# A change to a kernel

A Trainium2 kernel in raw Bass. Each change is traced through the code before it is run; then its result is given, and at the end why.

## The inputs

From the reference program:

~~~python
D_MODEL = 1024
BATCH = 1
SEQ = 256
DEPTH = 2
N_META = 16
BLOCK = 128
PAD = BLOCK - N_META
MLA_HEADS = 8
MLA_NOPE = 64
MLA_ROPE = 32
MLA_QK = MLA_NOPE + MLA_ROPE
MLA_V = 64
Q_LORA = 384
KV_LORA = 256
ROPE_BASE = 10000.0
FOX_HEADS = 8
FOX_DIM = 64
CONV_WIDTH = 3
D_FF = 4 * D_MODEL
EPS = 1e-6
NEG = -1e30
N_EVEN = (DEPTH + 1) // 2
N_ODD = DEPTH // 2
ATTN_SPLITS = (Q_LORA, KV_LORA, MLA_ROPE, FOX_HEADS * FOX_DIM, FOX_HEADS * FOX_DIM, FOX_HEADS * FOX_DIM, FOX_HEADS)
ATTN_IN = Q_LORA + KV_LORA + MLA_ROPE + 3 * FOX_HEADS * FOX_DIM + FOX_HEADS
MIX_OUT = MLA_HEADS * MLA_V + FOX_HEADS * FOX_DIM
N_MIXERS = 2
N_A = (DEPTH + 1) // 2
N_B = DEPTH // 2
CHUNK = 128
A_WIDTH = 2 * D_MODEL
A_GROUPS = 8
A_GDIM = A_WIDTH // A_GROUPS
B_WIDTH = 3 * D_MODEL // 2
B_HEADS = 6
B_HDIM = B_WIDTH // B_HEADS
B_CONV = 4
LRU_C = 8.0
D_FF_2 = 3 * D_MODEL
FFN_CONV = 3
_drawn_inputs = setup_inputs
def setup_inputs(seed=0):
    out = dict(first_inputs(seed))
    for name, value in second_inputs(seed + 1).items():
        if name != "x":
            out[name + "_2"] = value
    return out
def setup_inputs(seed=0):
    import zlib
    import numpy as np
    out = dict(_drawn_inputs(seed))
    spreads = {}
    factors = {'g_mix': 3.1,
     'g_mlp': 2.843,
     'g_cq': 8.0,
     'g_ckv': 8.0,
     'g_q_mla': 8.0,
     'g_k_mla': 8.0,
     'g_q_fox': 8.0,
     'g_k_fox': 8.0,
     'b_forget': 63.408,
     'a_v_gain_2': 55.352,
     'b_conv_b_2': 200.0,
     'b_b_a_2': 200.0,
     'b_b_x_2': 200.0,
     'f_conv_b_2': 55.832,
     'norm_mix_2': 7.354,
     'norm_ffn_2': 8.0,
     'a_b_s_2': 8.0,
     'b_w_a_2': 64.0,
     'b_w_x_2': 47.528,
     'b_lambda_2': 51.944,
     'b_w_in_2': 8.0,
     'b_conv_w_2': 8.0,
     'b_w_out_2': 8.0}
    for name, (base, spread) in spreads.items():
        noise = np.random.default_rng([zlib.crc32(name.encode()), seed]).standard_normal(out[name].shape)
        drawn = base * np.exp(spread * noise) if base else spread * noise
        out[name] = __import__('jax').numpy.asarray(drawn.astype(out[name].dtype))
    for name, factor in factors.items():
        out[name] = (out[name] * factor).astype(out[name].dtype)
    return out
~~~

## The kernel

This version passes the check below. Parts that the changes do not touch are left out, as marked.

~~~python
from contextlib import ExitStack
import numpy as np
import concourse.bass as bass
from concourse import mybir
F32 = mybir.dt.float32
F32R = mybir.dt.float32r
ACT = mybir.ActivationFunctionType
ALU = mybir.AluOpType
AX = mybir.AxisListType
P = 128
D = 1024
SEQ = 256
# ... lines 13 to 19 left out
NOPE, ROPE, QK, DV = 64, 32, 96, 64
# ... lines 21 to 25 left out
NA = 2 * D // P
NB = 3 * D // 2 // P
# ... lines 28 to 33 left out
PHASES = [
# ... lines 35 to 38 left out
    ("b_in", 32, 8, 24), ("b_out", 16, 6, 8),
    ("f1_up", 48, 8, 48), ("f1_down", 32, 6, 8),
]
B_ORDER = [("x", 0), ("x", 1), ("x", 2), ("x", 3), ("x", 4), ("x", 5), ("r", 0), ("x", 6), ("x", 7), ("r", 1),
           ("x", 8), ("x", 9), ("r", 2), ("x", 10), ("x", 11), ("r", 3), ("g", 0), ("g", 1), ("g", 2), ("r", 4),
           ("g", 3), ("r", 5)] + [("g", i) for i in range(4, NB)]
B_AT = {unit: k for k, unit in enumerate(B_ORDER)}
B_R3, B_R5 = B_AT["r", 3], B_AT["r", 5]
# ... lines 47 to 61 stand in the diff
    def __init__(self, n, units, blocks, tiles, unit0, tile0):
        self.name, self.units, self.blocks, self.tiles = n, units, blocks, tiles
        self.unit0, self.tile0 = unit0, tile0
        self.bodies = units // UB
        self.next = None
        self.shift = 2 if n in ("b_out", "f1_up", "f1_down") else 0
# ... lines 68 to 77 left out
def param_columns():
    sizes = [("g_mix0", 8), ("g_mlp0", 8), ("g_mix1", 8), ("g_mlp1", 8), ("norm_mix0", 8), ("norm_ffn0", 8),
# ... lines 80 to 82 left out
             ("v_gain", NA), ("b_conv_w", 4 * NB), ("b_conv_b", NB), ("b_b_a", NB), ("b_b_x", NB),
             ("lam", NB), ("f_conv_w0", 3 * 2 * NH2), ("f_conv_b0", 2 * NH2), ("f_conv_w1", 3 * 2 * NH2),
# ... lines 85 to 90 left out
NORM_GAIN = ["g_mix0", "g_mlp0", "g_mix1", "g_mlp1", "norm_mix0", "norm_ffn0", "norm_mix1", "norm_ffn1",
# ... lines 92 to 103 left out
def program(nc, x_in, w8, w6, params_in, consts_in, rows_in, pad_in, ws_in, bs_in, out):
# ... lines 105 to 107 left out
    with ctx:
        def sem(name):
            return ctx.enter_context(nc.semaphore(name))
        def keep(name, shape, dt=F32):
            return ctx.enter_context(nc.sbuf_tensor(name, shape, dt))
        raw = keep("raw", [P, RAW, 2 * UB * P])
        whi = keep("whi", [P, HLR, UB * P], F32R)
        wlo = keep("wlo", [P, HLR, UB * P], F32R)
        h = keep("h", [P, KT, T0])
        with ExitStack() as a:
            early = a.enter_context(nc.sbuf_tensor("early", [P, 2 * KT, T0], F32))
        xhi = keep("xhi", [P, KT, T0], F32R)
        xlo = keep("xlo", [P, KT, T0], F32R)
        params = keep("params", [P, npar])
        consts = keep("consts", [P, NCONST])
        rstd = keep("rstd", [P, T0])
        root = keep("root", [P, T0])
        ssum = keep("ssum", [P, T0])
# ... lines 126 to 132 stand in the diff
            chi = part("chi", [P, KT, T0], F32R)
            clo = part("clo", [P, KT, T0], F32R)
            q_mla = part("q_mla", [P, HEADS, T0])
            k_mla = part("k_mla", [P, HEADS, T0])
            q_fox = part("q_fox", [P, HEADS, T0])
            k_fox = part("k_fox", [P, HEADS, T0])
# ... lines 139 to 160 left out
        with ExitStack() as a:
            hhi2 = a.enter_context(nc.sbuf_tensor("hhi2", [P, NH2, SEQ], F32R))
            hlo2 = a.enter_context(nc.sbuf_tensor("hlo2", [P, NH2, SEQ], F32R))
            act2 = a.enter_context(nc.sbuf_tensor("act2", [P, 2, SEQ], F32))
            work1 = a.enter_context(nc.sbuf_tensor("work1", [P, NA, SEQ], F32))
            work2 = a.enter_context(nc.sbuf_tensor("work2", [P, NA * SEQ], F32))
            ws = a.enter_context(nc.sbuf_tensor("ws", [P, GROUPS * P], F32))
            bs = a.enter_context(nc.sbuf_tensor("bs", [P, GROUPS, P], F32))
            work3 = a.enter_context(nc.sbuf_tensor("work3", [P, NB * SEQ], F32))
# ... lines 170 to 186 left out
        v_a, v_atok = work1, work2[:, :].rearrange("p (c n) -> p c n", c=2)
        ws_s = work3[:, 0:2 * GROUPS * P].rearrange("p (c n) -> p c n", c=2)
        xb = work2[:, 0:NB * SEQ].rearrange("p (t n) -> p t n", t=NB)
        decay = work3[:, :].rearrange("p (t n) -> p t n", t=NB)
        def h_gate(t):
            if t < 4:
                return work1[:, NB + t, :]
            if t < 8:
                return work2[:, (NB + t - 4) * SEQ:(NB + t - 3) * SEQ]
            return ws[:, (t - 8) * SEQ:(t - 7) * SEQ]
        def h_gates(t, n):
            if t < 4:
                return work1[:, NB + t:NB + t + n, :]
            if t < 8:
                flat = work2[:, (NB + t - 4) * SEQ:(NB + t - 4 + n) * SEQ]
# ... lines 202 to 207 stand in the diff
        ps = ctx.enter_context(nc.psum_tensor("ps", [P, 8, 512], F32))
        ident = consts[:, K_IDENT:K_IDENT + P]
        mask = consts[:, K_MASK:K_MASK + P]
        ones = consts[:, K_ONES:K_ONES + P]
        cos4, sin4 = consts[:, K_COS:K_COS + T0], consts[:, K_SIN:K_SIN + T0]
        def par(name, i=0, n=1, rows=slice(0, P)):
            a, _ = pcol[name]
            if isinstance(i, int):
                return params[rows, a + i:a + i + n]
            return params[rows, bass.ds(i + a, n)]
# ... lines 218 to 225 left out
        tile_free = sem("tile_free")
# ... lines 227 to 235 left out
        uhi_done = sem("uhi_done")
        ulo_done = sem("ulo_done")
        gate_free = sem("gate_free")
# ... lines 239 to 241 left out
        def s(name):
            if name not in S:
                S[name] = sem(name)
            return S[name]
        b_tiles = [(kind, f, i) for kind, f in B_ORDER for i in range(4 if kind == "r" else 1)]
# ... lines 247 to 250 left out
        def ahead_b(eng, fn, k):
            n = k + LA - len(B_ORDER)
            if n < 0:
                ahead(eng, fn, ph["b_in"], k // UB, k % UB, False)
# ... lines 255 to 257 left out
        b_in = ph["b_in"]
        first_slots = [b_in.unit0 + 27, b_in.unit0 + 28, b_in.unit0 + 29, b_in.unit0 + b_in.units]
        hid0, at = {}, 0
        for name, n in (("mlp0_up", NH1), ("conv_in", KT), ("mlp1_up", NH1), ("a_u", NA), ("f0_up", NH2),
                        ("b_x", NB), ("b_in", NB), ("f1_up", NH2)):
            hid0[name] = at
            at += n
        made = {"mlp0_down": hid0["mlp0_up"], "conv_out": hid0["conv_in"], "mlp1_down": hid0["mlp1_up"],
                "a_out": hid0["a_u"], "f0_down": hid0["f0_up"], "b_out": hid0["b_in"], "f1_down": hid0["f1_up"]}
# ... lines 267 to 299 left out
        def split_lo(dve, rnd, j, blocks, shift=0, free=None):
            slot, col, n, w = (j // 2) % RAW, (j % 2) * blocks * P, blocks * P, (j + shift) % HLR
            dve.wait_ge(whi_done, rnd * UB + (j + 1))
            nc.vector.tensor_tensor(wlo[:, w, 0:n], raw[:, slot, col:col + n], whi[:, w, 0:n].bitcast(F32),
                                    ALU.subtract).then_inc(wlo_done, 3 if free == first_slots[0] else 1)
# ... lines 305 to 318 left out
        EARLY = ("attn_in", "mlp0_up", "conv_in", "mlp1_up", "a_v", "f0_up", "b_in", "f1_up")
# ... lines 320 to 333 left out
        def pe_wide(pe, p, c0, t, segs, src, made_by, norm=None, after_attention=False):
# ... lines 335 to 337 left out
            def body(it, first):
                rnd = it + p.unit0 // UB
                for j in range(UB):
                    seg, jt = j % segs, j // segs
                    bank = jt % ring + (4 - ring)
                    if seg == 0 and not (after_attention and jt < 4):
                        pe.wait_ge(tile_free, it * per + (p.tile0 + jt - ring + 1))
# ... lines 345 to 347 left out
                    rhs = [x_rhs(seg * p.blocks + b, c0, t, *src) for b in range(p.blocks)]
# ... lines 349 to 366 left out
        def act_root(act, n, c0, t, p=None):
# ... lines 368 to 370 left out
            nc.scalar.activation(root[:, c0:c0 + t], ps[:, 4, 0:t], ACT.Sqrt, scale=1.0 / D,
                                 bias=par("eps")).then_inc(root_done, 1)
# ... lines 373 to 383 left out
        def act_gained(act, n, kt, c0, t):
            nc.scalar.activation(xhi[:, kt, c0:c0 + t], h[:, kt, c0:c0 + t], ACT.Identity,
                                 scale=par(NORM_GAIN[n], kt)).then_inc(xhi_done, 1)
        def dve_xlo(dve, n, kt, c0, t):
            dve.wait_ge(xhi_done, kt + (8 * n + 1))
            nc.vector.scalar_tensor_tensor(out=xlo[:, kt, c0:c0 + t], in0=h[:, kt, c0:c0 + t],
                                           scalar=par(NORM_GAIN[n], kt), in1=xhi[:, kt, c0:c0 + t].bitcast(F32),
                                           op0=ALU.mult, op1=ALU.subtract).then_inc(xlo_done, 1)
        def act_square(act, n, kt, slot, c0, t):
            if not isinstance(kt, int) or 8 * n + kt >= 2:
                act.wait_ge(ssum_done, kt + (9 * n))
            nc.scalar.activation(sq[:, slot, 0:t], h[:, kt, c0:c0 + t], ACT.Square).then_inc(sq_done, 1)
        def act_xhi(act, n, kt, slot, c0, t):
            act.wait_ge(xg_done, kt + (8 * n + 1))
            nc.scalar.activation(xhi[:, kt, c0:c0 + t], xg[:, slot, 0:t], ACT.Copy).then_inc(xhi_done, 1)
# ... lines 399 to 402 left out
        def pool_xlo(pool, n, kt, slot, c0, t):
            pool.wait_ge(xhi_done, kt + (8 * n + 1))
            nc.gpsimd.tensor_tensor(xlo[:, kt, c0:c0 + t], xg[:, slot, 0:t],
                                    xhi[:, kt, c0:c0 + t].bitcast(F32), ALU.subtract).then_inc(xlo_done, 1)
        def pool_ssum(pool, n, kt, slot, c0, t):
            pool.wait_ge(sq_done, kt + (8 * n + 1))
            pool.wait_ge(ssum_done, kt + (9 * n + 1))
            nc.gpsimd.tensor_tensor(ssum[:, c0:c0 + t], ssum[:, c0:c0 + t], sq[:, slot, 0:t],
                                    ALU.add).then_inc(ssum_done, 1)
        def dve_residual(dve, p, segs, n, c0, t):
            per = UB // segs
            ring = 4 if per >= 4 else 2
            def body(it, last):
                for j in range(UB):
                    if j % segs != segs - 1:
                        ahead(dve, split_lo, p, it, j, last)
                    if j % segs == segs - 1:
# ... lines 420 to 423 left out
                        nc.vector.tensor_tensor(hh, ps[:, jt % ring + (4 - ring), 0:t], hh,
                                                ALU.add).then_inc(tile_free, 1)
# ... lines 426 to 516 left out
        def act_ffn_up(act, p, layer):
# ... lines 518 to 525 left out
            def body(it, last):
                for j in range(UB):
# ... lines 528 to 532 left out
                    nc.scalar.activation(cb[:, j % 4, :], tmp[:, j % 2, 0:SEQ], ACT.Identity,
                                         scale=par(f"f_conv_w{layer}", it * (3 * UB) + 3 * j + 2),
                                         bias=par(f"f_conv_b{layer}", k)).then_inc(conv, 1)
# ... lines 536 to 564 left out
        def dve_log_sigmoid(dve, z, e, t1, t2, res, done, exp_asked, exp_done):
            ops = [
                lambda: nc.vector.tensor_scalar(t1, e, 2.0, None, ALU.add),
                lambda: nc.vector.reciprocal(t1, t1),
                lambda: nc.vector.tensor_tensor(e, e, t1, ALU.mult),
                lambda: nc.vector.tensor_tensor(t1, e, e, ALU.mult),
                lambda: nc.vector.tensor_scalar(t2, t1, ATANH[0], None, ALU.mult)]
            ops += [
                lambda c=c: nc.vector.scalar_tensor_tensor(out=t2, in0=t2, scalar=c, in1=t1, op0=ALU.add, op1=ALU.mult)
                for c in ATANH[1:]]
            ops += [
                lambda: nc.vector.scalar_tensor_tensor(out=t2, in0=t2, scalar=1.0, in1=e, op0=ALU.add, op1=ALU.mult),
                lambda: nc.vector.tensor_scalar(t1, z, 0.0, None, ALU.min),
                lambda: nc.vector.scalar_tensor_tensor(out=res, in0=t2, scalar=-2.0, in1=t1, op0=ALU.mult,
                                                       op1=ALU.add)]
            nc.vector.scalar_tensor_tensor(out=t1, in0=z, scalar=-1.0, in1=z, op0=ALU.mult,
                                           op1=ALU.min).then_inc(done, 1)
            dve.wait_ge(done, 1)
            nc.vector.tensor_copy(e, t1).then_inc(exp_asked, 1)
            yield
            dve.wait_ge(exp_done, 1)
            for k, op in enumerate(ops):
                op().then_inc(done, 1)
                dve.wait_ge(done, k + 2)
                if k % 3 == 2:
                    yield
# ... lines 591 to 662 left out
        def _(sp):
# ... lines 664 to 709 left out
        def _(pe):
# ... lines 711 to 884 left out
            def scores(j):
# ... lines 886 to 895 left out
                if kind == "d":
                    _, k, rows, _, _ = heads[i * HEADS]
# ... lines 898 to 908 left out
                q, k, rows, _, hd = heads[i]
# ... lines 910 to 950 left out
            def values(i):
                _, _, _, w, hd = heads[i]
# ... lines 953 to 1083 left out
            for part in range(2):
                for kt in range(KT):
# ... lines 1086 to 1091 left out
                    if kt == 0:
                        def need(b, first=hid0["b_in"] + 6 * part):
                            pe.wait_ge(ulo_done, first + b + 1)
# ... lines 1095 to 1103 left out
            nc.tensor.matmul(ps[:, 4, 0:SEQ], ones, sq[:, 1, 0:SEQ], start=False, stop=True).then_inc(stat_done, 1)
        @block.vector
        def _(dve):
# ... lines 1107 to 1112 left out
            def first_xlo(kt):
# ... lines 1114 to 1117 left out
                nc.vector.scalar_tensor_tensor(out=xlo[:, kt, :], in0=h[:, kt, :], scalar=par(NORM_GAIN[0], kt),
                                               in1=xhi[:, kt, :].bitcast(F32), op0=ALU.mult,
                                               op1=ALU.subtract).then_inc(xlo_done, 1)
# ... lines 1121 to 1143 left out
            def inverse_lo(n):
                dve.wait_ge(n_hi, n + 1)
                nc.vector.tensor_tensor(inv[32:40, n % 2, :], rms[:, n % 2, :], inv[0:HEADS, n % 2, :].bitcast(F32),
                                        ALU.subtract).then_inc(n_lo, 1)
# ... lines 1148 to 1155 left out
            def k_normed(i, o):
# ... lines 1157 to 1160 left out
                nc.vector.scalar_tensor_tensor(out=k_mla[0:64, 2 * i + o, :], in0=k_pair[HALF[o], i, :],
                                               scalar=par("g_k_nope", rows=HALF[o]), in1=ps[HALF[o], bank, 0:T0],
# ... lines 1163 to 1166 left out
            def query_scale():
# ... lines 1168 to 1177 left out
                nc.vector.tensor_reduce(q_d[0:META, 0:1], q_diag[0:META, :], AX.X, ALU.add).then_inc(c, 1)
# ... lines 1179 to 1206 left out
            def low(i):
# ... lines 1208 to 1210 left out
                nc.vector.tensor_tensor(clo[rows, t, C1:T0], ps[rows, 4 + i % 2, 0:T1],
                                        chi[rows, t, C1:T0].bitcast(F32), ALU.subtract).then_inc(olo_done, 1)
# ... lines 1213 to 1233 left out
            for t in range(N_TL):
# ... lines 1235 to 1239 left out
                src = ps[:, tile_bank(t), 0:T0]
# ... lines 1241 to 1255 left out
                if t == TL_PE:
                    nc.vector.tensor_tensor(logit, src[0:8, :], rstd[0:8, :], ALU.mult).then_inc(s("logit"), 1)
                    nc.vector.tensor_tensor(k_pe[64:128, :], src[64:128, :], rstd[64:128, :],
                                            ALU.mult).then_inc(tile_free, 1)
                elif TL_FV <= t < TL_CKV:
                    nc.vector.tensor_tensor(v_fm[:, 1, t - TL_FV, :], src, rstd[:, :], ALU.mult).then_inc(tile_free, 1)
                elif TL_CKV <= t < TL_KN:
                    kt = 3 + t - TL_CKV if t < TL_CQ else t - TL_CQ
                    g = par("g_ckv", kt - 3) if t < TL_CQ else par("g_cq", kt)
                    dve.wait_ge(c_sq, t - TL_CKV + 1)
                    nc.vector.scalar_tensor_tensor(out=clo[:, kt, :], in0=src, scalar=g,
                                                   in1=chi[:, kt, :].bitcast(F32), op0=ALU.mult,
                                                   op1=ALU.subtract).then_inc(c_lo, 1)
                elif TL_V <= t < TL_Q:
                    if t == TL_V:
                        dve.wait_ge(c_rstd, 1)
                    nc.vector.tensor_tensor(v_fm[:, 0, t - TL_V, :], src, kv_rstd, ALU.mult).then_inc(tile_free, 1)
                elif t >= TL_Q and t in dve_tiles:
# ... lines 1274 to 1276 left out
                    if Q_KIND[x] == "nope":
                        for o in range(2):
                            ins = nc.vector.tensor_scalar(q_mla[0:64, 2 * Q_AT[x] + o, :], src[HALF[o], :],
                                                          par("g_q_nope", rows=HALF[o]), None, ALU.mult)
                            ins.then_inc(tile_free if o else s("half_tile"), 1)
                    elif Q_KIND[x] == "rope":
                        nc.vector.scalar_tensor_tensor(out=q_rope[:, Q_AT[x], :], in0=src, scalar=par("g_q_rope"),
                                                       in1=cos4, op0=ALU.mult, op1=ALU.mult).then_inc(tile_free, 1)
                    else:
                        nc.vector.scalar_tensor_tensor(out=q_swap[:, Q_AT[x], :], in0=src, scalar=par("g_q_swap"),
                                                       in1=sin4, op0=ALU.mult, op1=ALU.mult).then_inc(tile_free, 1)
                if t == TL_PE:
                    c = s("fg_step")
                    dve.wait_ge(s("logit"), 1)
                    nc.vector.tensor_scalar(logit, logit, par("b_forget", rows=slice(0, 8)), None,
                                            ALU.add).then_inc(s("logit"), 1)
# ... lines 1293 to 1297 left out
                if t == 7:
                    dve.wait_ge(s("fg_exp"), 1)
                    nc.vector.tensor_scalar(f_t1, e_z, 2.0, None, ALU.add).then_inc(c, 1)
# ... lines 1301 to 1304 left out
                if t == 14:
                    dve.wait_ge(fg_log, 1)
                    nc.vector.tensor_tensor_scan(f_t2, ones[0:8, 0:1].broadcast_to([8, T0]), f_log,
                                                 0.0, ALU.mult, ALU.add).then_inc(fg_sum, 1)
                if t == 16:
                    dve.wait_ge(c_root, 1)
                    nc.vector.reciprocal(kv_rstd, kv_root).then_inc(c_rstd, 1)
                if t == 28:
                    inverse_lo(2)
            for st in range(4, NIT + 4):
                step(st)
# ... lines 1316 to 1325 stand in the diff
            dve_residual(dve, ph["mlp0_down"], 4, 2, C1, T1)
            dve_rstd(dve, 2, C1, T1, ph["conv_in"])
            p = ph["conv_in"]
            for k in range(3 * UB):
                ahead(dve, split_lo, p, k // UB, k % UB, k // UB == 2)
                j, part_ = k // 3, k % 3
                dve.wait_ge(unit_done, p.unit0 + k + 1)
                g, y, x, c = gate_c[:, j, :], conv_y[:, j, :], tmp[:, part_ % 2, 0:T1], s("conv_step")
                nc.vector.tensor_tensor(x if part_ else g, ps[:, k % 4, 0:T1], rstd[:, C1:T0],
                                        ALU.mult).then_inc(tile_free, 1)
                if part_ == 0:
                    continue
                dve.wait_ge(tile_free, p.tile0 + k + 1)
                if part_ == 1:
                    nc.vector.tensor_tensor(g, x, g, ALU.mult).then_inc(c, 1)
                    dve.wait_ge(c, 4 * j + 1)
                    nc.vector.tensor_scalar(y, g[:, 0:SEQ], par("conv_w", 3 * j), None, ALU.mult).then_inc(c, 1)
                    for tap in (1, 2):
                        dve.wait_ge(c, 4 * j + 1 + tap)
                        nc.vector.scalar_tensor_tensor(out=y, in0=g[:, tap:tap + SEQ],
                                                       scalar=par("conv_w", 3 * j + tap), in1=y,
                                                       op0=ALU.mult, op1=ALU.add).then_inc(c, 1)
                else:
                    dve.wait_ge(c, 4 * j + 4)
                    dve.wait_ge(ulo_done, hid0["conv_in"] + j - 1)
# ... lines 1351 to 1356 left out
            def scaled(p, ready):
                def body(it, last):
                    for j in range(UB):
# ... lines 1360 to 1363 left out
                        nc.vector.tensor_tensor(tmp[:, j % 2, 0:SEQ], ps[:, j % 4, 0:SEQ], rstd[:, META:T0],
                                                ALU.mult).then_inc(tile_free, 1)
# ... lines 1366 to 1381 left out
            for f in range(NA):
                dve.wait_ge(s("sv_ps"), f + 1)
                b3 = bs[:, f // 2, :].unsqueeze(1).broadcast_to([P, 2, P])
                nc.vector.scalar_tensor_tensor(
                    out=v_a[:, f, :].rearrange("p (c n) -> p c n", c=2),
                    in0=ps[:, 4 + f % 4, 0:SEQ].rearrange("p (c n) -> p c n", c=2),
                    scalar=par("v_gain", f), in1=b3, op0=ALU.mult, op1=ALU.add).then_inc(s("sv_done"), 1)
# ... lines 1389 to 1393 left out
            dve_rstd(dve, 6, META, SEQ, ph["b_in"])
            p = ph["b_in"]
            dve.wait_ge(s("lam_done"), 1)
            c = s("b_conv_step")
            def taps(f):
                x, y = tmp[:, f % 2, 0:SEQ], xb[:, f, :]
                dve.wait_ge(s("b_tap3"), f + 1)
                for tap in (2, 1, 0):
                    o = 3 - tap
                    if o > 1:
                        dve.wait_ge(c, 2 * f + o - 1)
                    ins = nc.vector.scalar_tensor_tensor(out=y[:, o:SEQ], in0=x[:, 0:SEQ - o],
                                                         scalar=par("b_conv_w", 4 * f + tap), in1=y[:, o:SEQ],
# ... lines 1407 to 1414 stand in the diff
                    if kind == "x" and f >= 2:
                        dve.wait_ge(u_done, hid0["b_x"] + f - 1)
                    o = tmp[:, f % 2, 0:SEQ] if kind == "x" else h_gate(f)
                    nc.vector.tensor_tensor(o, ps[:, b_bank(kind, f), 0:SEQ], rstd[:, META:T0],
                                            ALU.mult).then_inc(tile_free, 1)
                if pending is not None:
                    taps(pending)
                pending = f if kind == "x" else None
# ... lines 1423 to 1444 stand in the diff
                    nc.vector.tensor_tensor(xb[:, m:m + 2, :], xb[:, m:m + 2, :], work1[:, m:m + 2, :],
                                            ALU.mult).then_inc(s("b_term"), 2)
                for m in B_SCAN.get(k, ()):
                    dve.wait_ge(s("b_term"), m + 1)
                    nc.vector.tensor_tensor_scan(work1[:, m, :], decay[:, m, :], xb[:, m, :], 0.0, ALU.mult,
                                                 ALU.add).then_inc(s("b_scan"), 1)
                if k in B_MULT:
                    m = B_MULT[k]
                    dve.wait_ge(s("b_scan"), m + 2)
# ... lines 1454 to 1464 stand in the diff
                hh = h[:, kt, META:T0]
                nc.vector.tensor_tensor(hh, ps[:, b_out_bank[kt], 0:SEQ], hh, ALU.add).then_inc(tile_free, 1)
                ahead(dve, split_lo, q, 1, kt, True)
                dve_xlo(dve, 7, kt, META, SEQ)
            dve_rstd(dve, 7, META, SEQ, ph["f1_up"])
# ... lines 1470 to 1472 left out
            for kt in range(KT):
                hh = h[:, kt, META:T0]
                nc.vector.scalar_tensor_tensor(out=hh, in0=hh, scalar=par("norm_final", kt), in1=rstd[:, META:T0],
                                               op0=ALU.mult, op1=ALU.mult).then_inc(out_ready, 1)
        @block.scalar
        def _(act):
# ... lines 1479 to 1482 left out
            nc.scalar.activation(four[:, 0:1], chi[:, 0, 0:1].bitcast(F32), ACT.Sqrt).then_inc(s("sqrt_ready"), 1)
            act.wait_ge(small_in, 16)
            def first_xhi(kt):
                act.wait_ge(x_loaded[kt // 2], 16)
                nc.scalar.activation(xhi[:, kt, :], h[:, kt, :], ACT.Identity,
                                     scale=par(NORM_GAIN[0], kt)).then_inc(xhi_done, 2)
# ... lines 1489 to 1494 left out
            for j in range(1, LA + 1):
# ... lines 1496 to 1500 left out
                for kt in range(3 * j - 3, min(3 * j, KT)):
                    nc.scalar.activation(first_sq[kt], h[:, kt, :], ACT.Square).then_inc(sq_done, 1)
# ... lines 1503 to 1510 left out
            def roots(n):
                act.wait_ge(n_ss, n + 1)
                if n == 3:
# ... lines 1514 to 1516 left out
                    nc.scalar.activation(q_inv[:, 0:2, :], q_inv[:, 0:2, :], ACT.Sqrt, scale=1.0 / QK,
                                         bias=par("eps3")).then_inc(s("q_root"), 1)
                    nc.scalar.activation(q_inv[0:META, 2, :], q_inv[0:META, 2, :], ACT.Sqrt, scale=1.0 / QK,
                                         bias=par("eps3", rows=slice(0, META))).then_inc(n_root, 1)
# ... lines 1521 to 1523 left out
                bias = par("eps2", rows=slice(0, HEADS)) if n != 2 else 0.0
                nc.scalar.activation(rms[:, n % 2, :], ps[0:HEADS, 6 + (n in (1, 2)), 0:T0], ACT.Sqrt,
                                     scale=1.0 / (NOPE, NOPE, QK)[n], bias=bias).then_inc(n_root, 1)
# ... lines 1527 to 1542 left out
            def exps(j):
# ... lines 1544 to 1548 left out
                for r, (n, a, z) in enumerate(parts(j)):
                    scale = NOPE ** -0.5
                    if kind == "d" and i == 1:
                        scale = q_d[0:META, 0:1]
                    if kind == "h" and i >= HEADS:
                        scale = q_inv[:, r, i - HEADS:i - HEADS + 1]
                    nc.scalar.activation(prob[j % 3][0:n, a:z], ps[0:n, b, a:z], ACT.Exp, bias=sf[0:n, 1, r:r + 1],
                                         scale=scale, accum_out=sf[0:n, 2, r:r + 1]).then_inc(ex_done, 1)
# ... lines 1557 to 1599 left out
            for t in range(N_TL):
# ... lines 1601 to 1604 left out
                src = ps[:, tile_bank(t), 0:T0]
# ... lines 1606 to 1613 left out
                if t == 16:
                    act.wait_ge(c_ss, 1)
                    nc.scalar.activation(kv_root, ps[:, 6, 0:T0], ACT.Sqrt, scale=1.0 / 256,
                                         bias=par("eps2")).then_inc(c_root, 1)
                if t == TL_KN:
                    act.wait_ge(kpe_scaled, 1)
                    act.wait_ge(c_root, 1)
                    nc.scalar.activation(k_square[64:96, :], k_scaled[64:96, :], ACT.Square).then_inc(kpe_sq, 1)
                    nc.scalar.activation(k_square[96:P, :], kv_root[96:P, :], ACT.Square).then_inc(kpe_sq, 1)
# ... lines 1623 to 1631 left out
                if t in fox_tiles:
                    k = fox_tiles.index(t)
                    nc.scalar.activation(squares[:, k, :], src, ACT.Square).then_inc(n_sq[k // 4], 1)
                    nc.scalar.activation(wide3[:, k, :], src, ACT.Copy).then_inc(raw_read, 1)
                elif TL_CKV <= t < TL_KN:
                    i = t - TL_CKV
                    kt = 3 + i if t < TL_CQ else t - TL_CQ
                    g = par("g_ckv", kt - 3) if t < TL_CQ else par("g_cq", kt)
                    act.wait_ge(fox_out, 8 if i < 4 else 10)
                    nc.scalar.activation(chi[:, kt, :], src, ACT.Identity, scale=g).then_inc(c_hi, 1)
                    nc.scalar.activation(c_sq_at[i], src, ACT.Square).then_inc(c_sq, 1)
                elif TL_KN <= t < TL_V:
# ... lines 1644 to 1647 left out
                    nc.scalar.activation(k_sq_at[i], src, ACT.Square).then_inc(n_sq[2], 1)
                    nc.scalar.activation(k_pair[:, i, :], src, ACT.Copy).then_inc(raw_read, 1)
                elif t >= TL_Q and Q_KIND[t - TL_Q] != "swap":
                    nc.scalar.activation(q_sq[:, t - TL_Q, :], src, ACT.Square).then_inc(n_sq[3], 1)
                if t == 3:
                    act_root(act, 0, 0, T0)
                if t == 5:
                    act.wait_ge(s("fg_exp_asked"), 1)
                    nc.scalar.activation(e_z, e_z, ACT.Exp).then_inc(s("fg_exp"), 1)
# ... lines 1657 to 1664 left out
                    act.wait_ge(pad_done, 32)
                    f = f_t2.unsqueeze(1).broadcast_to([HEADS, HEADS, T0])
                    act.dma_start(q_fox[64:72, :, :], f).then_inc(fox_done, 16)
                    act.dma_start(k_fox[96:104, :, :], f).then_inc(fox_done, 16)
            for st in range(3, NIT + 3):
                step(st)
# ... lines 1671 to 1677 stand in the diff
            act_residual(act, ph["mlp0_down"], 4, 2, C1, T1)
            act_root(act, 2, C1, T1, ph["conv_in"])
            p = ph["conv_in"]
            for k in range(3 * UB + 1):
                if k < 3 * UB:
                    ahead(act, split_hi, p, k // UB, k % UB, k // UB == 2)
                if k and k % 3 == 0:
                    j = k // 3 - 1
                    act.wait_ge(u_done, hid0["conv_in"] + j + 1)
                    nc.scalar.activation(hhi1[:, j, 0:SEQ], act1[:, j % 2, 0:SEQ], ACT.Copy).then_inc(uhi_done, 1)
# ... lines 1688 to 1696 left out
            def body(it, last):
                for j in range(UB):
                    ahead(act, split_hi, p, it, j, last)
                    k = it * UB + j
                    act.wait_ge(tile_free, k + (p.tile0 + 1))
                    nc.scalar.activation(v_a[:, k, :], tmp[:, j % 2, 0:SEQ], ACT.Gelu_apprx_tanh).then_inc(s("av_gelu"), 1)
            loop_peeled(act, p.bodies, body)
            for f in range(NA // 4):
                if f == 3:
                    act.wait_ge(s("av_stat"), 1)
                    nc.scalar.activation(root[:, 0:2], ps[:, 4, 0:2], ACT.Sqrt, scale=1.0 / (2 * D),
                                         bias=par("eps")).then_inc(s("av_root"), 1)
# ... lines 1709 to 1712 left out
            def body_u(it, last):
                for j in range(UB):
                    ahead(act, split_hi, p2, it, j, last)
                    k = it * UB + j
                    act.wait_ge(tile_free, k + (p2.tile0 + 1))
                    act.wait_ge(u_done, k + (hid0["a_u"] - 1))
                    nc.scalar.activation(act2[:, j % 2, :], tmp[:, j % 2, 0:SEQ],
                                         ACT.Gelu_apprx_tanh).then_inc(s("au_gelu"), 1)
                    if k:
                        high_u(k - 1)
            def high_u(k):
                act.wait_ge(u_done, k + (hid0["a_u"] + 1))
                nc.scalar.activation(hhi2[:, k, :], xg[:, k % 2, 0:SEQ], ACT.Copy).then_inc(uhi_done, 1)
# ... lines 1726 to 1731 left out
            act_root(act, 6, META, SEQ, ph["b_in"])
            p = ph["b_in"]
            for k in range(B_STEPS):
                ahead_b(act, split_hi, k)
                if 1 <= k <= len(B_ORDER) and B_ORDER[k - 1][0] == "x":
                    f = B_ORDER[k - 1][1]
                    act.wait_ge(tile_free, p.tile0 + sum(x[0] != "r" for x in B_ORDER[:k]))
                    nc.scalar.activation(xb[:, f, :], tmp[:, f % 2, 0:SEQ], ACT.Identity, scale=par("b_conv_w", 4 * f + 3),
# ... lines 1740 to 1745 stand in the diff
                        else:
# ... lines 1747 to 1787 stand in the diff
                act.wait_ge(tile_free, q.tile0 + kt + 1)
                act_gained(act, 7, kt, META, SEQ)
                act_square(act, 7, kt, kt % 2, META, SEQ)
            act_root(act, 7, META, SEQ, ph["f1_up"])
            act_ffn_up(act, ph["f1_up"], 1)
# ... lines 1793 to 1795 left out
        def _(pool):
# ... lines 1797 to 1801 left out
            for kt in range(KT):
                pool.wait_ge(sq_done, kt + 1)
                pool.wait_ge(ssum_done, kt + 1)
                nc.gpsimd.tensor_tensor(ssum[:, :], ssum[:, :], first_sq[kt], ALU.add).then_inc(ssum_done, 1)
# ... lines 1806 to 1817 left out
            for a in ATANH[1:]:
                pool.wait_ge(c, at)
                nc.gpsimd.tensor_scalar(t2, t2, a, None, ALU.add).then_inc(c, 1)
# ... lines 1821 to 1824 left out
            nc.gpsimd.tensor_scalar(t2, t2, 1.0, -2.0, ALU.add, ALU.mult).then_inc(c, 1)
# ... lines 1826 to 1829 left out
            pool.wait_ge(tile_free, 1)
            nc.gpsimd.tensor_tensor(f_log, z, t2, ALU.add).then_inc(fg_log, 1)
            a, b, ab = slice(64, 96), slice(96, 128), slice(64, 128)
            pool.wait_ge(tile_free, 1)
# ... lines 1834 to 1836 left out
            nc.gpsimd.tensor_scalar(k_gain[ab, :], k_scaled[ab, :], par("g_k_pe", rows=ab), None,
# ... lines 1838 to 1843 left out
            nc.gpsimd.tensor_tensor(k_rot[0:32, :], k_cos[a, :], k_turned[a, :], ALU.add).then_inc(k_turn, 1)
            pool.wait_ge(k_turn, 1)
            nc.gpsimd.tensor_tensor(k_rot[a, :], k_cos[a, :], k_turned[a, :], ALU.add).then_inc(k_turn, 1)
# ... lines 1847 to 1856 left out
            for x in range(3):
                pool.wait_ge(c, x + 1)
                nc.gpsimd.tensor_tensor(q_eps, q_eps, c_sq_at[2 + x], ALU.add).then_inc(c, 1)
# ... lines 1860 to 1876 left out
            for i in range(HEADS):
# ... lines 1878 to 1884 left out
                nc.gpsimd.tensor_tensor(q_mla[64:96, i, :], q_rope[r, i // 4, :], q_swap[r, i // 4, :],
                                        ALU.add).then_inc(q_out, 1)
# ... lines 1887 to 1891 left out
            for k in range(2):
                nc.gpsimd.tensor_tensor(q_inv[:, k, :], q_part[:, 2 * k, :], q_part[:, 2 * k + 1, :],
                                        ALU.add).then_inc(s("q_stats_sum"), 1)
# ... lines 1895 to 1903 left out
            for j in range(UB):
                pool.wait_ge(uhi_done, hid0["conv_in"] + j + 1)
                nc.gpsimd.tensor_tensor(hlo1[:, j, 0:SEQ], act1[:, j % 2, 0:SEQ], hhi1[:, j, 0:SEQ].bitcast(F32),
                                        ALU.subtract).then_inc(ulo_done, 1)
# ... lines 1908 to 1913 left out
            def body(it):
                for j in range(UB):
                    k = it * UB + j
                    pool.wait_ge(s("av_gelu"), k + 1)
                    nc.gpsimd.tensor_tensor(sq[:, j % 2, 0:SEQ], v_a[:, k, :], v_a[:, k, :],
# ... lines 1919 to 1921 left out
                    nc.gpsimd.tensor_tensor(ssum[:, META:T0], ssum[:, META:T0], sq[:, j % 2, 0:SEQ],
                                            ALU.add).then_inc(c, 1)
# ... lines 1924 to 1929 left out
            def low_u(k):
                pool.wait_ge(uhi_done, k + (hid0["a_u"] + 1))
                nc.gpsimd.tensor_tensor(hlo2[:, k, :], xg[:, k % 2, 0:SEQ], hhi2[:, k, :].bitcast(F32),
                                        ALU.subtract).then_inc(ulo_done, 1)
            for k in range(NA):
                pool.wait_ge(s("au_gelu"), k + 1)
                pool.wait_ge(ulo_done, hid0["a_u"] + k - 1)
                nc.gpsimd.tensor_tensor(xg[:, k % 2, 0:SEQ], act2[:, k % 2, :], v_a[:, k, :],
# ... lines 1938 to 1943 left out
            pool_ffn_up(pool, ph["f0_up"], 0)
            pool_residual(pool, ph["f0_down"], 4, 6, META, SEQ)
            for k in range(2, B_R3 + 2):
                if B_ORDER[k - 2][0] == "x":
                    t = B_ORDER[k - 2][1]
# ... lines 1949 to 1954 stand in the diff
def blocks_of(w):
    k, n = w.shape
    return w.reshape(k // P, P, n // P, P).transpose(0, 2, 1, 3)
def units_by_tile(w, blocks):
    b = blocks_of(w)
# ... lines 1960 to 1969 left out
def lay_out(i):
# ... lines 1971 to 1994 left out
    mixer_b = np.stack([kinds[kind][k] for kind, k in B_ORDER])
# ... lines 1996 to 2016 left out
    v = {
# ... lines 2018 to 2028 left out
        "b_b_a": cols(i["b_b_a_2"].reshape(-1)), "b_b_x": cols(i["b_b_x_2"].reshape(-1)),
        "lam": cols(i["b_lambda_2"]), "f_conv_w0": pair_cols(i["f_conv_w_2"][0]),
# ... lines 2031 to 2033 left out
    columns, _ = param_columns()
    assert all(v[n].shape == (P, k) for n, (_, k) in columns.items())
# ... lines 2036 to 2081 left out
~~~

## The check

Each version is built for the chip and then run in the instruction-level simulator with its race detector on. The run must end, and the outputs must be finite and agree with the reference within bounds. A version can fail by a data race, a semaphore race, a deadlock, NaN or inf, wrong values, a read of memory that it has not written, or a refusal by the build. The simulator fills memory that was never written with NaN and refuses most reads of bytes that still belong to an earlier tile.

## Change 1, to the kernel above

~~~diff
--- before.py
+++ after.py
@@ -47,15 +47,15 @@
 def steps(first, *tiles):
     return {first + i: x for i, x in enumerate(tiles)}
 B_DECAY = {**steps(B_R3, (0, 1), (2, 3), (4, 5)), **steps(B_R5 + 4, (6, 7), (8, 9), (10, 11))}
-B_MINUS = {**steps(B_R3 + 2, 0, 2, 4), B_R5 + 7: 6, B_R5 + 8: 8, B_R5 + 9: 10}
-B_SQUARE = {B_R5 + 7: (6, 8), B_R5 + 8: (10,)}
-B_ROOT = {**steps(B_R5, (0,), (3,)), **steps(B_R5 + 9, (6,), (9,))}
-B_TERM = {**steps(B_R5 + 1, (0,), (2,), (4,)), **steps(B_R5 + 10, (6,), (8, 10))}
-B_GELU = {**steps(B_R5 + 2, ((0, 4),), ((4, 2),)), **steps(B_R5 + 11, ((6, 2),), ((8, 4),))}
-B_SCAN = {**steps(B_R5 + 2, (0, 1), (2, 3), (4, 5)), **steps(B_R5 + 11, (6, 7), (8, 9), (10, 11))}
-B_MULT = {**steps(B_R5 + 3, 0, 2, 4), **steps(B_R5 + 12, 6, 8, 10)}
-B_HIGH = {**steps(B_R5 + 5, 0, 2, 4), **steps(B_R5 + 13, 6, 8, 10)}
-B_LOW = {**steps(B_R5 + 5, 0, 2, 4), **steps(B_R5 + 14, 6, 8, 10)}
+B_MINUS = {**steps(B_R3 + 2, 0, 2, 4), B_R5 + 7: 10}
+B_SQUARE = steps(B_R5 + 4, 6, 8, 10)
+B_ROOT = {**steps(B_R5, (0,), (3,)), **steps(B_R5 + 7, (6,), (9,))}
+B_TERM = {**steps(B_R5 + 1, (0,), (2,), (4,)), **steps(B_R5 + 8, (6,), (8, 10))}
+B_GELU = {**steps(B_R5 + 2, ((0, 4),), ((4, 2),)), **steps(B_R5 + 9, ((6, 2),), ((8, 4),))}
+B_SCAN = {**steps(B_R5 + 2, (0, 1), (2, 3), (4, 5)), **steps(B_R5 + 10, (6, 7), (8, 9), (10, 11))}
+B_MULT = {**steps(B_R5 + 3, 0, 2, 4), **steps(B_R5 + 11, 6, 8, 10)}
+B_HIGH = {**steps(B_R5 + 5, 0, 2, 4), **steps(B_R5 + 12, 6, 8, 10)}
+B_LOW = {**steps(B_R5 + 5, 0, 2, 4), **steps(B_R5 + 13, 6, 8, 10)}
 B_STEPS = len(B_ORDER) + KT
 B_BANKS = (0, 1, 2, 3, 5, 6, 7)
 class Phase:
@@ -126,7 +126,7 @@
         sq = keep("sq", [P, 2, T0])
         xg = keep("xg", [P, 2, T0])
         tmp = keep("tmp", [P, 2, T0])
-        log_lam = keep("log_lam", [P, NB])
+        half_lam = keep("half_lam", [P, NB])
         with ExitStack() as a:
             def part(name, shape, dt=F32):
                 return a.enter_context(nc.sbuf_tensor(name, shape, dt))
@@ -202,6 +202,8 @@
             else:
                 flat = ws[:, (t - 8) * SEQ:(t - 8 + n) * SEQ]
             return flat.rearrange("p (t n) -> p t n", t=n)
+        def square_b(t):
+            return act2[:, 0:2, :] if t == 8 else (xg if t == 10 else sq)[:, :, 0:SEQ]
         cb = work3[:, 0:4 * SEQ].rearrange("p (t n) -> p t n", t=4)
         gg = work3[:, 4 * SEQ:6 * SEQ].rearrange("p (t n) -> p t n", t=2)
         half = work3[:, 6 * SEQ:8 * SEQ].rearrange("p (t n) -> p t n", t=2)
@@ -1316,10 +1318,12 @@
                 if st in LATE_LO:
                     to(LATE_LO[st])
             dve.wait_ge(s("params_loaded"), 16)
-            for _ in dve_log_sigmoid(dve, par("lam", 0, NB), log_lam[:, :], tmp[:, 0, 0:NB], tmp[:, 1, 0:NB],
+            for _ in dve_log_sigmoid(dve, par("lam", 0, NB), half_lam[:, :], tmp[:, 0, 0:NB], tmp[:, 1, 0:NB],
                             tmp[:, 0, NB:2 * NB], s("lam_step"), s("lam_exp_asked"), s("lam_exp")):
                 pass
-            nc.vector.tensor_scalar(log_lam[:, :], tmp[:, 0, NB:2 * NB], 8.0, None, ALU.mult).then_inc(s("lam_done"), 1)
+            nc.vector.tensor_scalar(half_lam[:, :], tmp[:, 0, NB:2 * NB], 4.0, None, ALU.mult).then_inc(s("lam_done"), 1)
+            nc.vector.tensor_scalar(par("b_b_a", 0, 2 * NB), par("b_b_a", 0, 2 * NB), 0.5, None,
+                                    ALU.mult).then_inc(s("gate_bias_done"), 1)
             dve_residual(dve, ph["attn_out"], 1, 1, C1, T1)
             dve_rstd(dve, 1, C1, T1, ph["mlp0_up"])
             dve_mlp_up(dve, ph["mlp0_up"], C1, T1)
@@ -1407,8 +1411,16 @@
                                                          op0=ALU.mult, op1=ALU.add)
                     ins.then_inc(c if tap else u_done, 1)
             pending = None
+            def low_b(m):
+                dve.wait_ge(uhi_done, hid0["b_in"] + m + 2)
+                nc.vector.tensor_tensor(hlo2[:, m:m + 2, :], xb[:, m:m + 2, :], hhi2[:, m:m + 2, :].bitcast(F32),
+                                        ALU.subtract).then_inc(ulo_done, 2)
             for k in range(B_STEPS):
+                if k == B_R5 + 7:
+                    low_b(B_LOW[k])
                 ahead_b(dve, split_lo, k)
+                if k in B_LOW and k != B_R5 + 7:
+                    low_b(B_LOW[k])
                 kind, f = B_ORDER[k] if k < 30 else (None, None)
                 if kind in ("x", "g"):
                     dve.wait_ge(unit_done, p.unit0 + k + 1)
@@ -1423,22 +1435,22 @@
                 if k >= 1 and k <= len(B_ORDER) and B_ORDER[k - 1][0] == "r":
                     m = 2 * B_ORDER[k - 1][1]
                     dve.wait_ge(gate_free, 2 * m + 4)
-                    nc.vector.tensor_tensor(xb[:, m:m + 2, :], xb[:, m:m + 2, :], act2[:, 0:2, :],
-                                            ALU.mult).then_inc(s("b_ix"), 2)
+                    nc.vector.scalar_tensor_tensor(out=xb[:, m:m + 2, :], in0=act2[:, 0:2, :], scalar=1.0,
+                                                   in1=xb[:, m:m + 2, :], op0=ALU.add,
+                                                   op1=ALU.mult).then_inc(s("b_ix"), 2)
                 if k in B_MINUS:
                     m = B_MINUS[k]
                     if m < 6:
                         dve.wait_ge(s("b_exp"), m + 2)
                         if m:
                             dve.wait_ge(s("b_m2"), m)
-                        nc.vector.tensor_tensor(sq[:, :, 0:SEQ], decay[:, m:m + 2, :], decay[:, m:m + 2, :],
+                        nc.vector.tensor_tensor(square_b(m), decay[:, m:m + 2, :], decay[:, m:m + 2, :],
                                                 ALU.mult).then_inc(s("b_aa"), 2)
                     dve.wait_ge(s("b_tanh"), m + 2)
                     dve.wait_ge(s("b_aa"), m + 2)
-                    a2 = act2[:, 0:2, :] if m == 8 else sq[:, :, 0:SEQ]
-                    nc.vector.scalar_tensor_tensor(out=work1[:, m:m + 2, :], in0=a2, scalar=1.0,
+                    nc.vector.scalar_tensor_tensor(out=work1[:, m:m + 2, :], in0=square_b(m), scalar=1.0,
                                                    in1=work1[:, m:m + 2, :], op0=ALU.add,
-                                                   op1=ALU.mult).then_inc(s("b_m2"), 2)
+                                                   op1=ALU.mult).then_inc(s("b_m2" if m < 6 else "b_m2_last"), 2)
                 for m in B_TERM.get(k, ()):
                     dve.wait_ge(s("b_mult"), m + 2)
                     dve.wait_ge(s("b_ix"), m + 2)
@@ -1454,11 +1466,6 @@
                     dve.wait_ge(s("b_gelu"), m + 2)
                     nc.vector.tensor_tensor(xb[:, m:m + 2, :], work1[:, m:m + 2, :], h_gates(m, 2),
                                             ALU.mult).then_inc(u_done, 2)
-                if k in B_LOW:
-                    m = B_LOW[k]
-                    dve.wait_ge(uhi_done, hid0["b_in"] + m + 2)
-                    nc.vector.tensor_tensor(hlo2[:, m:m + 2, :], xb[:, m:m + 2, :], hhi2[:, m:m + 2, :].bitcast(F32),
-                                            ALU.subtract).then_inc(ulo_done, 2)
             q = ph["b_out"]
             for kt in range(KT):
                 dve.wait_ge(unit_done, q.unit0 + KT + kt + 1)
@@ -1671,7 +1678,7 @@
                 if st in LATE_HI:
                     to(LATE_HI[st])
             act.wait_ge(s("lam_exp_asked"), 1)
-            nc.scalar.activation(log_lam[:, :], log_lam[:, :], ACT.Exp).then_inc(s("lam_exp"), 1)
+            nc.scalar.activation(half_lam[:, :], half_lam[:, :], ACT.Exp).then_inc(s("lam_exp"), 1)
             act_residual(act, ph["attn_out"], 1, 1, C1, T1)
             act_root(act, 1, C1, T1, ph["mlp0_up"])
             act_hidden(act, ph["mlp0_up"], hhi1, act1, T1)
@@ -1740,6 +1747,8 @@
                                          bias=par("b_conv_b", f)).then_inc(s("b_tap3"), 1)
                 kind, f = B_ORDER[k] if k < 30 else (None, None)
                 if kind == "r":
+                    if f == 0:
+                        act.wait_ge(s("gate_bias_done"), 1)
                     for i in range(4):
                         if i == 3:
                             act.wait_ge(unit_done, p.unit0 + k + 1)
@@ -1747,41 +1756,45 @@
                             act.wait_ge(s("inner_tile"), 3 + 3 + 7 + (3 * f + i + 1))
                         src, t = ps[:, b_bank("r", f, i), 0:SEQ], 2 * f + i % 2
                         if i < 2:
-                            nc.scalar.activation(work1[:, t, :], src, ACT.Sigmoid,
+                            nc.scalar.activation(work1[:, t, :], src, ACT.Tanh, scale=0.5,
                                                  bias=par("b_b_a", t)).then_inc(gate_free, 1)
                         else:
                             if t >= 2:
                                 act.wait_ge(s("b_ix"), t - 1)
-                            nc.scalar.activation(act2[:, t % 2, :], src, ACT.Sigmoid,
+                            nc.scalar.activation(act2[:, t % 2, :], src, ACT.Tanh, scale=0.5,
                                                  bias=par("b_b_x", t)).then_inc(gate_free, 1)
                 if k >= 2 and k - 2 < len(B_ORDER) and B_ORDER[k - 2][0] == "x":
                     t = B_ORDER[k - 2][1]
                     act.wait_ge(u_done, hid0["b_x"] + t + 1)
                     nc.scalar.activation(hhi2[:, t, :], xb[:, t, :], ACT.Copy).then_inc(uhi_done, 1)
-                for t in B_DECAY.get(k, ()):
-                    L = log_lam[:, t:t + 1]
-                    act.wait_ge(gate_free, 4 * (t // 2) + t % 2 + 1)
-                    act.wait_ge(s("lam_done"), 1)
-                    nc.scalar.activation(decay[:, t, :], work1[:, t, :], ACT.Exp, scale=L).then_inc(s("b_exp"), 1)
-                    act.wait_ge(s("b_exp"), t + 1)
-                    nc.scalar.activation(work1[:, t, :], work1[:, t, :], ACT.Tanh, scale=L).then_inc(s("b_tanh"), 1)
-                for t in B_ROOT.get(k, ()):
-                    act.wait_ge(s("b_m2"), t + 3)
-                    nc.scalar.activation(work1[:, t:t + 3, :], work1[:, t:t + 3, :], ACT.Sqrt,
-                                         scale=-1.0).then_inc(s("b_mult"), 3)
-                for t, n in B_GELU.get(k, ()):
-                    act.wait_ge(tile_free, p.tile0 + sum(x[0] != "r" for x in B_ORDER[:B_AT["g", t + n - 1] + 1]))
-                    nc.scalar.activation(h_gates(t, n), h_gates(t, n), ACT.Gelu_apprx_tanh).then_inc(s("b_gelu"), n)
                 if k in B_HIGH:
                     t = B_HIGH[k]
                     act.wait_ge(u_done, hid0["b_in"] + t + 2)
                     nc.scalar.activation(hhi2[:, t:t + 2, :], xb[:, t:t + 2, :], ACT.Copy).then_inc(uhi_done, 2)
-                for t in B_SQUARE.get(k, ()):
+                for t in B_DECAY.get(k, ()):
+                    L = half_lam[:, t:t + 1]
+                    act.wait_ge(gate_free, 4 * (t // 2) + t % 2 + 1)
+                    act.wait_ge(s("lam_done"), 1)
+                    nc.scalar.activation(decay[:, t, :], work1[:, t, :], ACT.Exp, scale=L, bias=L).then_inc(s("b_exp"), 1)
+                    act.wait_ge(s("b_exp"), t + 1)
+                    nc.scalar.activation(work1[:, t, :], work1[:, t, :], ACT.Tanh, scale=L,
+                                         bias=L).then_inc(s("b_tanh"), 1)
+                if k in B_SQUARE:
+                    t = B_SQUARE[k]
                     act.wait_ge(s("b_exp"), t + 2)
-                    act.wait_ge(s("b_m2"), t if t == 10 else 6)
-                    act.wait_ge(s("b_ix"), NB)
-                    a2 = act2[:, 0:2, :] if t == 8 else sq[:, :, 0:SEQ]
-                    nc.scalar.activation(a2, decay[:, t:t + 2, :], ACT.Square).then_inc(s("b_aa"), 2)
+                    if t == 6:
+                        act.wait_ge(s("b_m2"), 6)
+                        act.wait_ge(s("b_ix"), NB)
+                    nc.scalar.activation(square_b(t), decay[:, t:t + 2, :], ACT.Square).then_inc(s("b_aa"), 2)
+                for t in B_ROOT.get(k, ()):
+                    act.wait_ge(s("b_m2"), min(t + 4, 10) if t else 4)
+                    if t == 9:
+                        act.wait_ge(s("b_m2_last"), 2)
+                    nc.scalar.activation(work1[:, t:t + 3, :], work1[:, t:t + 3, :], ACT.Sqrt,
+                                         scale=-0.25).then_inc(s("b_mult"), 3)
+                for t, n in B_GELU.get(k, ()):
+                    act.wait_ge(tile_free, p.tile0 + sum(x[0] != "r" for x in B_ORDER[:B_AT["g", t + n - 1] + 1]))
+                    nc.scalar.activation(h_gates(t, n), h_gates(t, n), ACT.Gelu_apprx_tanh).then_inc(s("b_gelu"), n)
             q = ph["b_out"]
             for kt in range(KT):
                 ahead(act, split_hi, q, 1, kt, True)
@@ -1949,6 +1962,13 @@
                     pool.wait_ge(uhi_done, hid0["b_x"] + t + 1)
                     nc.gpsimd.tensor_tensor(hlo2[:, t, :], xb[:, t, :], hhi2[:, t, :].bitcast(F32),
                                             ALU.subtract).then_inc(ulo_done, 1)
+            for m in (6, 8):
+                pool.wait_ge(s("b_aa"), m + 2)
+                nc.gpsimd.tensor_scalar(square_b(m), square_b(m), 1.0, None, ALU.add).then_inc(s("b_plus"), 1)
+                pool.wait_ge(s("b_plus"), m // 2 - 2)
+                pool.wait_ge(s("b_tanh"), m + 2)
+                nc.gpsimd.tensor_tensor(work1[:, m:m + 2, :], square_b(m), work1[:, m:m + 2, :],
+                                        ALU.mult).then_inc(s("b_m2"), 2)
             pool_residual(pool, ph["b_out"], 2, 7, META, SEQ)
             pool_ffn_up(pool, ph["f1_up"], 1)
             pool_residual(pool, ph["f1_down"], 4, 8, META, SEQ)
~~~

### Trace

**Step 1. The hunks.**
- Schedule tables: B_MINUS keeps 0, 2, 4 and one late entry, 10. B_SQUARE becomes step → one tile. Late ROOT, TERM, GELU, SCAN, MULT, HIGH and LOW move one or two steps earlier.
- `log_lam` becomes `half_lam`, [P, NB], same size.
- `square_b(t)`: act2 for 8, xg for 10, otherwise sq.
- DVE prologue: factor 4.0 instead of 8.0; new in-place halving of `par("b_b_a", 0, 2 * NB)`, semaphore `gate_bias_done`.
- DVE loop: `low_b` runs at the head of the step, before `ahead_b` at B_R5 + 7.
- DVE: `b_ix` becomes (act2 + 1) * xb; MINUS uses `square_b` and increments `b_m2` or `b_m2_last`.
- Scalar: Exp on `half_lam`; Sigmoid becomes Tanh with scale 0.5; HIGH comes before DECAY; SQUARE comes before ROOT; ROOT has new waits and scale -0.25.
- Pool: for m = 6, 8, adds 1 to the square and multiplies into work1, incrementing `b_plus` and `b_m2`.

**Step 2. The tables as numbers.** B_ORDER has r0 at 6, r1 at 9, r2 at 12, r3 at 15, g0..g2 at 16..18, r4 at 19, g3 at 20, r5 at 21 and g4..g11 at 22..29. So B_R3 = 15, B_R5 = 21 and B_STEPS = 38.
- DECAY: 15 (0,1), 16 (2,3), 17 (4,5), 25 (6,7), 26 (8,9), 27 (10,11).
- MINUS: 17: 0, 18: 2, 19: 4, 28: 10. SQUARE: 25: 6, 26: 8, 27: 10.
- ROOT: 21 (0), 22 (3), 28 (6), 29 (9). TERM: 22 (0), 23 (2), 24 (4), 29 (6), 30 (8, 10).
- HIGH: 26, 27, 28 for 0, 2, 4. LOW: the same three steps.

**Step 3. Are the halved biases the right bytes, and ordered?** `param_columns` lists `("b_b_a", NB), ("b_b_x", NB)` next to each other, so 24 columns from b_b_a cover both. DVE increments `gate_bias_done` on the write, and the scalar queue waits for it at r0, `if f == 0`, before any Tanh reads a bias. The operand is SBUF on VectorE with an immediate, which is legal. This closes at that wait.

**Step 4. Is the arithmetic still the same?** Sigmoid(z) = (1 + tanh(z/2)) / 2, and scale 0.5 with a halved bias gives tanh(z/2) = u. Decay was exp(8L·sigmoid); now it is exp(4L·u + 4L), the same value, by `scale=L, bias=L`. The Tanh of the same argument gives (a² − 1)/(a² + 1), and times (1 + a²) gives a² − 1. The `b_ix` value is (u + 1)·x, twice the old one; Sqrt with scale -0.25 gives half the old root. The factors cancel, and the values agree.

**Step 5. `half_lam` ordering.** DVE writes it after the generator's last wait on `lam_step`; the scalar queue waits `lam_done` before reading it as scale or bias. The earlier Exp in place lies between `lam_exp_asked` and `lam_exp`. Ordered.

**Step 6. The early MINUS entries.** At k = 17, m = 0: DVE waits `b_exp` ≥ 2, squares into sq (`b_aa` = 2), waits `b_tanh` ≥ 2, and increments `b_m2` to 2. At k = 18, m = 2: it waits `b_m2` ≥ 2 before rewriting sq, then `b_m2` = 4. At k = 19, m = 4: `b_aa` = 6 and `b_m2` = 6. The name expression gives "b_m2" for these, since m < 6. The next MINUS on DVE is m = 10 at k = 28, on `b_m2_last`.

**Step 7. What does each ROOT wait for?** The line is `act.wait_ge(s("b_m2"), min(t + 4, 10) if t else 4)`, which parses as (min(t + 4, 10)) if t else 4.
- t = 0, k = 21: 4, and tiles 0..2 need the pairs 0 and 2. Met at DVE k = 18.
- t = 3, k = 22: min(7, 10) = 7. Tiles 3..5 need only 6, and the removed line asked `t + 3` = 6.
- t = 6, k = 28: 10. t = 9, k = 29: 10, plus `b_m2_last` ≥ 2.

Can `b_m2` reach 7 while the scalar queue stands at k = 22?

**Step 8. Every source of `b_m2`.** DVE supplies 2 + 2 + 2 = 6 and no more. The rest is the pool's `.then_inc(s("b_m2"), 2)` for m = 6 and 8. Pool m = 6 begins with `pool.wait_ge(s("b_aa"), m + 2)`, that is 8. `b_aa` has 6 from DVE. The next 2 come from the scalar Square for t = 6, at `k in B_SQUARE`, k = 25. Pool also needs `b_tanh` ≥ 8, and the Tanh for 6 and 7 sits in DECAY at k = 25.

Both instructions stand behind ROOT (3) in the same scalar program. The PSUM page in the Trainium skill describes the ScalarE queue as strict FIFO, so k = 25 cannot overtake the k = 22 wait. The cycle is: scalar k = 22 waits for `b_m2` 7; that needs pool m = 6; that needs `b_aa` 8; that needs scalar k = 25.

**Step 9. Could another path raise `b_m2`?** The changed MINUS, ROOT, SQUARE and pool lines are printed whole, and the former version's only increments of it were the MINUS ones. The wait is "greater or equal", so 6 does not meet 7. Downstream, DVE TERM (2) at k = 23 waits `b_mult` ≥ 4, while ROOT (0) gave 3, so DVE stops as well. Nothing breaks the cycle.

**Step 10. Anything met before k = 22?** At r steps, act2 is overwritten only after `b_ix` ≥ t − 1: for t = 2 that is 1, met by the +2 of the first pair, and for t = 3 it is 2. The DVE `b_ix` instruction waits `gate_free` ≥ 2m + 4, all four tiles of the r unit. Work1 is read by Exp, then rewritten by Tanh after `b_exp` ≥ t + 1. No unordered pair appears here.

**Step 11. The remaining places.** `low_b(0)` at DVE k = 26 waits for HIGH 0 at scalar k = 26, which depends on MULT 0 at DVE k = 24: no cycle. At k = 28, `low_b(4)` needs HIGH 4, after the scalar queue's `ahead_b`; that helper's body is partly left out. In the pool block, `b_plus` is 1, then 2, and waits m // 2 − 2 = 1, 2 match. The pool operands are all SBUF. Square t = 6 waits `b_m2` ≥ 6 before rewriting sq and `b_ix` ≥ 12 covers the later act2 use. All of this lies past the stopped wait.

**Step 12. Weighing.** The value algebra and bias ordering hold. The threshold of 7 at ROOT (3), with only 6 available until the scalar queue itself goes on, stops every schedule. The forecast is a hang with the scalar queue at k = 22, the pool waiting for `b_aa` 8 and DVE waiting for `b_mult` 4.

Verdict before the run: it deadlocks (chance of passing: 2 in 100).

### Result

The version deadlocked.

~~~text
DeadlockException: Deadlock detected!
simulate(): machine quiescent with 43 timeline(s) still parked — deadlock:
  core 0 I-11081: parked on SemWait { wait: SyncWait { sync_type: semaphore, id: 111, ant_name: Some("whi_done"), wait_mode: sem_ge_imm, wait_value: Some(347), wait_reg: None }, receive_overhead_ns: 7 }
  core 0 I-14079: parked on SemWait { wait: SyncWait { sync_type: semaphore, id: 227, ant_name: Some("b_m2"), wait_mode: sem_ge_imm, wait_value: Some(7), wait_reg: None }, receive_overhead_ns: 4 }
  core 0 I-15698: parked on SemWait { wait: SyncWait { sync_type: semaphore, id: 225, ant_name: Some("b_aa"), wait_mode: sem_ge_imm, wait_value: Some(8), wait_reg: None }, receive_overhead_ns: 35 }
  core 0 I-15945: parked on SemWait { wait: SyncWait { sync_type: semaphore, id: 112, ant_name: Some("wlo_done"), wait_mode: sem_ge_reg, wait_value: None, wait_reg: Some("SP_tmp_233") }, receive_overhead_ns: 0 }
  core 0 I-7287: parked on SemWait { wait: SyncWait { sync_type: semaphore, id: 112, ant_name: Some("wlo_done"), wait_mode: sem_ge_imm, wait_value: Some(347), wait_reg: None }, receive_overhead_ns: 29 }
[cut]
~~~

## Trying a fix

Steps 7 to 9 found it: I-14079, parked on `b_m2` 7, is ROOT (3), and I-15698, parked on `b_aa` 8, is the pool at m = 6. The thresholds must be 4, 6, 10 and 10, the increments that finish each root's tiles.

~~~diff
--- before.py
+++ after.py
@@ -1788,5 +1788,5 @@
                     nc.scalar.activation(square_b(t), decay[:, t:t + 2, :], ACT.Square).then_inc(s("b_aa"), 2)
                 for t in B_ROOT.get(k, ()):
-                    act.wait_ge(s("b_m2"), min(t + 4, 10) if t else 4)
+                    act.wait_ge(s("b_m2"), min(t + 4 - t % 2, 10))
                     if t == 9:
                         act.wait_ge(s("b_m2_last"), 2)
~~~

For t = 0, 3, 6, 9 the line gives 4, 6, 10, 10. DVE alone supplies 6, so the scalar queue reaches Square 6 at k = 25 and the pool can add its 4. The pool's increments come after the wait for 6, so no count is ambiguous. The risk is a fault past the old stop: the late `low_b` steps, `ahead_b` with its partly unprinted helper, or the reuse of xg. The printed orders there look closed. Chance of passing: 88 in 100.

The patched version passed the check.

The run confirms that the four thresholds 4, 6, 10 and 10 are reachable and that the steps behind the old stop pass the check; the patched version was not run on a chip. The patch cures the fault: only t = 3 changes, from 7 to 6, and tiles 3 to 5 are finished at 6. It gives up no overlap and no part of the change, and the printed code shows no second place to mend.

## Why change 1 failed

The deciding rule, from the code: the increments that a wait needs must not depend, directly or through other engines' waits, on an instruction behind that wait in its own engine's program. Before the change the root of tiles 3 to 5 asked `t + 3` = 6, and DVE's MINUS entries supplied that by k = 19 with no help from a later scalar step. A chip would hang too (not run); the hang page of the Trainium skill names unsatisfiable semaphore waits as a cause.

The trace in hindsight. The forecast of a deadlock was right, and step 8 decided it.

Step 9 is right that DVE stops, but it names the wrong wait in "DVE TERM (2) at k = 23 waits `b_mult` ≥ 4 ... so DVE stops as well", and step 12 repeats it with "DVE waiting for `b_mult` 4". At step 23 DVE calls `ahead_b(dve, split_lo, k)` before TERM, and `split_lo` waits `whi_done`; the message shows such a wait, at 347, likely DVE's. The helper bodies that tie it to the scalar program are partly left out.

The pass of the patched version bears out the steps on values, biases and pool operands for the simulator only. The reuse of xg and the waits inside `ahead_b` rest in part on left-out lines, so for those the pass is the evidence and not the printed code.

To carry over. When a change splits a semaphore's increments between engines or moves a wait's threshold, list every increment with the waits before it, and check that the threshold is reachable without any increment that depends, even through another engine, on an instruction behind the wait in its own program. Recompute a closed formula for each index it serves, here t = 0, 3, 6 and 9.
